# A change to a kernel

A Trainium2 kernel in raw Bass. Each change is traced through the code before it is run; then its result is given, and at the end why.

## The inputs

From the reference program:

~~~python
D_MODEL = 1024
BATCH = 1
SEQ = 128
DEPTH = 2
DEC_BATCH = 1
DEC_SEQ = 512
PAST_LEN = 128
GRID_W = 64
N_ATT_LAYERS = (DEPTH + 1) // 2
N_SSD_LAYERS = DEPTH // 2
EPS = 1e-6
MIX_W = D_MODEL
DA_HEADS = 4
DA_HD = 64
DA_QK_W = DA_HEADS * 2 * DA_HD
DA_V_W = DA_HEADS * 2 * DA_HD
POOL_W = MIX_W - DA_V_W
POOL_WINDOWS = (2, 4, 8, 16)
POOL_GROUPS = 4
POOL_GC = POOL_W // POOL_GROUPS
ATT_IN_W = 2 * DA_QK_W + DA_V_W + POOL_W
Q_BLOCK = 128
ROPE_THETA = 10000.0
ROPE_NF = DA_HD // 4
SSD_DI = 2 * D_MODEL
SSD_HEADDIM = 64
SSD_HEADS = SSD_DI // SSD_HEADDIM
SSD_GROUPS = 4
SSD_STATE = 128
SSD_CONV = 3
SSD_CHUNK = 128
SSD_XBC_W = SSD_DI + 2 * SSD_GROUPS * SSD_STATE
SSD_IN_W = SSD_DI + SSD_XBC_W + 2 * SSD_HEADS
D_FF = 2816
FFN_CONV = 3
kernel_name = "hybrid_diffusion_diffattn_pool_ssd_step"
~~~

The reference program's inputs, by name, type and shape:

~~~text
x_prompt: float32 [1, 128, 1024]
x_sample: float32 [1, 512, 1024]
cache_k: float32 [1, 1, 128, 4, 2, 64]
cache_v: float32 [1, 1, 128, 4, 128]
state_ssm_fwd: float32 [1, 1, 32, 64, 128]
state_ssm_bwd: float32 [1, 1, 32, 64, 128]
c: float32 [1, 1024]
c_ctx: float32 [1024]
ada_w: float32 [2, 1024, 6144]
ada_b: float32 [2, 6144]
norm_mix_g: float32 [2, 1024]
norm_ffn_g: float32 [2, 1024]
att_w_in: float32 [1, 1024, 2048]
att_lambda: float32 [1, 4, 64]
att_subln_g: float32 [1, 128]
pool_w: float32 [1, 4, 128, 128]
pool_scale: float32 [1, 512]
att_w_out: float32 [1, 1024, 1024]
ssd_w_in: float32 [1, 1024, 5184]
ssd_conv_w: float32 [1, 3, 3072]
ssd_conv_b: float32 [1, 3072]
ssd_dt_bias: float32 [1, 2, 32]
ssd_a_log: float32 [1, 2, 32]
ssd_d: float32 [1, 32]
ssd_norm_g: float32 [1, 2048]
ssd_w_out: float32 [1, 2048, 1024]
ffn_w_up: float32 [2, 1024, 5632]
ffn_conv_w: float32 [2, 3, 5632]
ffn_conv_b: float32 [2, 5632]
ffn_w_down: float32 [2, 2816, 1024]
final_norm_g: float32 [1024]
~~~

## The kernel

This version passes the check below. Parts that the changes do not touch are left out, as marked.

~~~python
import math
from contextlib import ExitStack
import numpy as np
import concourse.bass as bass
from concourse import mybir
F32 = mybir.dt.float32
F32R = mybir.dt.float32r
ALU = mybir.AluOpType
ACT = mybir.ActivationFunctionType
AXX = mybir.AxisListType.X
P = 128
D = 1024
KD = D // P
NP_, NS = 128, 512
W = NP_ + 1 + NS + 1
# ... lines 16 to 22 left out
FF = 2816
# ... lines 24 to 27 left out
GH = 8
# ... lines 29 to 35 left out
T_F1 = T_O + 16
# ... lines 37 to 42 stand in the diff
              ("ada_b", 96), ("ssd_norm_g", 16), ("ssd_conv_w", 72), ("ssd_conv_b", 24), ("ffn_conv_w", 264),
              ("ffn_conv_b", 88))
PARAM_AT = {}
# ... lines 46 to 53 left out
    after = {}
# ... lines 55 to 108 left out
def ssd_schedule():
    after = {}
    def put(e, q, *ev):
        after.setdefault((e, q), []).append(ev)
    for g in range(GROUPS):
# ... lines 114 to 122 left out
        for c in range(CHUNKS):
            at = (3, 6, 10, 13, 16)[c]
# ... lines 125 to 153 left out
class Steps:
    def __init__(self, eng, sem):
        self.eng, self.sem, self.n, self.off = eng, sem, 0, 0
    def __call__(self, instruction):
        instruction.then_inc(self.sem, 1)
        self.n += 1
    def wait(self):
        self.eng.wait_ge(self.sem, self.off + self.n)
    def turn(self, i, per):
        self.mark, self.per, self.off = self.n, per, i * per
    def leave(self, turns):
        assert self.n - self.mark == self.per, (self.n - self.mark, self.per)
        self.n, self.off = self.mark + turns * self.per, 0
def bc(ap, at, n):
    shape = list(ap.shape)
    return ap.unsqueeze(at).broadcast_to(shape[:at] + [n] + shape[at:])
def build(nc, A, O):
    with ExitStack() as ctx:
        base = -(-nc.sbuf_base // 32) * 32
        top = [base]
        def at(name, shape, dt, offset):
            t = nc.alloc_sbuf_tensor_at(name, shape, dt, offset=offset)
            return t, offset + -(-4 * int(np.prod(shape[1:])) // 32) * 32
# ... lines 177 to 183 stand in the diff
                assert here[0] <= end, (name, here[0])
                return t
            return alloc
# ... lines 187 to 190 left out
        pmat = fixed("pmat", [P, 4, P])
        wdt_hi = fixed("wdt_hi", [P, KD, 64], F32R)
# ... lines 193 to 200 stand in the diff
        dtb_bc = fixed("dtb_bc", [P, 64])
        a_bc = fixed("a_bc", [P, 64])
        d_bc = fixed("d_bc", [P, 32])
# ... lines 204 to 206 left out
        y_hi, _ = at("y_hi", [P, 2 * KD, W], F32R, h_at)
        g_at = top[0]
        g_hi = fixed("g_hi", [P, KD, W], F32R)
        g_lo = fixed("g_lo", [P, KD, W], F32R)
# ... lines 211 to 221 stand in the diff
        a = phase(rest_at)
        sq = [a(f"sq{i}", [P, W]) for i in range(2)]
        diag = a("diag", [P, CHUNKS, P])
# ... lines 225 to 231 stand in the diff
        for _i in range(2):
            a(f"_padt{_i}", [P, W])
        x_in = a("x_in", [P, CHUNKS, D])
# ... lines 235 to 240 stand in the diff
        fg_bc = a("fg_bc", [P, D])
        y_out = [a(f"y_out{i}", [P, D]) for i in range(2)]
        a = phase(x_at)
        rope = a("rope", [P, 2, NS])
        inv_n = a("inv_n", [P, NP_ + NS])
# ... lines 246 to 293 left out
        def bank(b, n=512, o=0):
            return ps[:, 512 * b + o:512 * b + o + n]
        def sem(name):
# ... lines 297 to 303 stand in the diff
            "x_spilled", "x_back", "rope_in", "ck_dma", "cv_dma0", "cv_dma1"))
        inv_in = sem("inv_in")
        k_stored, v_stored, acs_stored, st_in_dma, st_stored, fg_in = (sem(n) for n in (
            "k_stored", "v_stored", "acs_stored", "st_in_dma", "st_stored", "fg_in"))
        R_in, R_used = [sem("R_in0"), sem("R_in1")], sem("R_used")
        w_hi_done, w_split, mm_done = sem("w_hi_done"), sem("w_split"), sem("mm_done")
        acc_free_dve, acc_free_act = sem("acc_free_dve"), sem("acc_free_act")
        dve_step, act_step = sem("dve_step"), sem("act_step")
# ... lines 312 to 318 stand in the diff
        qkv_raw, q_roped, k_roped, v_done, smax, pexp, att_a = (sem(n) for n in (
            "qkv_raw", "q_roped", "k_roped", "v_done", "smax", "pexp", "att_a"))
        aT_done, o_copied, o_sqd, o_ms, o_root, o_dg, o_n, o_hi, pool_in, pool_y, pool_hi, g_ready = (sem(n) for n in (
            "aT_done", "o_copied", "o_sqd", "o_ms", "o_root", "o_dg", "o_n", "o_hi", "pool_in", "pool_y", "pool_hi",
            "mix_ready"))
        ffn_id, ffn_silu, hm_done, ffn_hi, f_ready = (sem(n) for n in ("ffn_id", "ffn_silu", "hm_done", "ffn_hi",
                                                                       "ffn_ready"))
        dt_mm, dt_xb, dt_exp, da_done, acs_mm, acs_done, tot_w, acs_exp, wst_done, acsT_ps, acsT_done = (
            sem(n) for n in ("dt_mm", "dt_xb", "dt_exp", "da_done", "acs_mm", "acs_done", "tot_w", "acs_exp",
                             "wst_done", "acsT_ps", "acsT_done"))
        ssd_mm, ssd_free_act, ssd_free_dve = sem("ssd_mm"), sem("ssd_free_act"), sem("ssd_free_dve")
        conv_id, conv_silu, zs_done, tok_done, xw_done, st_done, seg_done, seg_exp, cbm_done, W_done, y_done = (
            sem(n) for n in ("conv_id", "conv_silu", "zs_done", "tok_done", "xw_done", "st_done", "seg_done",
                             "seg_exp", "cbm_done", "W_done", "y_done"))
        st_copied, yg_done = sem("st_copied"), sem("yg_done")
        yn_hi, y_ready, y_sqd, y_ss, yr_ms, yr_root, yr_dg, yr_rb, yr_done = (sem(n) for n in (
            "yn_hi", "y_ready", "y_sqd", "y_ss", "yr_ms", "yr_root", "yr_dg", "yr_rb", "yr_done"))
        fin_ps, fin_y, so_x, da_read, pmat_in = sem("fin_ps"), sem("fin_y"), sem("so_x"), sem("da_read"), sem("pmat_in")
        y_stored = [sem("y_stored0"), sem("y_stored1")]
# ... lines 338 to 373 left out
        w_ao = A["att_w_out"][0].rearrange(kp, p=P)
        w_ssd = A["ssd_w_in"][0].rearrange(kp, p=P)
        w_so = A["ssd_w_out"][0].rearrange(kp, p=P)
# ... lines 377 to 383 stand in the diff
                n = 0
                srcs = {
                    "c_ctx": A["c_ctx"].rearrange("(r c) -> r c", c=P), "c": A["c"].rearrange("o (r c) -> (o r) c", c=P),
# ... lines 387 to 406 left out
            def ada(s):
                l, c0 = divmod(s * 256, 6 * D)
                src = w_ada[l][:, :, c0:c0 + 256]
                if s < 8:
                    if s >= 5:
# ... lines 412 to 420 stand in the diff
            def load(slot, t, src, k=KD):
# ... lines 422 to 427 stand in the diff
                src = A["x_prompt"][0] if c == 0 else A["x_sample"][0, (c - 1) * P:c * P, :]
# ... lines 429 to 431 left out
            sp.dma_start(lam_in[:, :, :], A["att_lambda"][0].partition_broadcast(P)).then_inc(bcast_in, 16)
# ... lines 433 to 436 left out
            sp.dma_start(d_bc[:, :], A["ssd_d"][0].partition_broadcast(P)).then_inc(bcast_in, 16)
            sp.dma_start(pmat[:, :, :], A["pool_w"][0].rearrange("g c d -> c g d")).then_inc(pmat_in, 16)
# ... lines 439 to 447 stand in the diff
            sp.dma_start(rope[:, :, :], A["tables"][:, 4 * P:4 * P + 2 * NS].rearrange("p (a b) -> p a b", a=2)
                         ).then_inc(rope_in, 16)
            sp.dma_start(ck_in[:, :, :], A["cache_k"][0, 0].rearrange("t h c d -> t h (c d)")).then_inc(ck_dma, 16)
            sp.dma_start(inv_n[:, :], A["inv_n"][0].partition_broadcast(P)).then_inc(inv_in, 16)
            for h in range(2):
# ... lines 453 to 460 stand in the diff
                    sp.dma_start(O["new_cache_v"][0, 0, :, h, :], v_tok[h % 2][:, 0, :]).then_inc(v_stored, 16)
# ... lines 462 to 464 left out
                if t in (9, 12):
                    h = 2 + (t - 9) // 3
                    sp.wait_ge(*att_end(("PV", h - 2, 4)))
                    sp.dma_start(v_tok[h % 2][:, CHUNKS, :], A["cache_v"][0, 0, :, h, :]
# ... lines 469 to 476 stand in the diff
                    sp.wait_ge(*att_end(("trk", 3)))
                    sp.dma_start(O["new_cache_k"][0, 0, :, 3, :, :].rearrange("t c d -> t (c d)"), k_out[:, :]
                                 ).then_inc(k_stored, 16)
                if t > 16:
                    sp.wait_ge(pool_y, t - 16)
                    sp.dma_start(inv_n[:, :], A["inv_n"][t - 16].partition_broadcast(P)).then_inc(inv_in, 16)
            sp.wait_ge(g_ready, 8)
# ... lines 484 to 494 stand in the diff
                    def two_pairs(i):
                        for j in range(2):
# ... lines 497 to 527 stand in the diff
            def row_loads(n, d_):
# ... lines 529 to 541 left out
            def state_stores(g):
                for d_, name in enumerate(("new_state_fwd", "new_state_bwd")):
                    dst = O[name][0, 0, g * GH:(g + 1) * GH].rearrange("(q r) p n -> (r p) q n", r=2)
                    sp.wait_ge(*ssd_end(("stT", g, d_)))
                    sp.dma_start(dst, st_out[:, :, :]).then_inc(st_stored, 16)
# ... lines 547 to 584 left out
            for c in range(CHUNKS):
                dst = O["y_prompt"][0] if c == 0 else O["y_sample"][0, (c - 1) * P:c * P, :]
# ... lines 587 to 594 left out
        def _(pool):
            nc.gpsimd.memset(ones[:, :], 1.0).then_inc(ones_done, 1)
            def split(j, t, i, k):
# ... lines 598 to 607 left out
                nc.gpsimd.tensor_tensor(w_lo[j % 2][:, 0:k, :], raw[j][:, 0:k, :], w_hi[j % 2][:, 0:k, :].bitcast(F32),
                                        ALU.subtract).then_inc(w_split, 1)
# ... lines 610 to 618 left out
        def _(pe):
            mm, tr = nc.tensor.matmul, nc.tensor.transpose
# ... lines 621 to 630 left out
            def begin(t, a_):
                pe.wait_ge(w_split, t + 1)
                if isinstance(a_, int):
                    if a_ >= 2:
# ... lines 635 to 653 stand in the diff
                    ins = mm(bank(7, 1, c), buf[:, chunk_col(c):chunk_col(c) + P], ones[:, 0:1],
                             start=isinstance(m, int) and m == 0 and c == 0,
                             stop=isinstance(m, int) and m == 7 and c == CHUNKS - 1, skip_group_check=True)
                ins.then_inc(ss_done, 1)
            def rb(src, pair=4):
                mm(bank(pair, P), ones[:, :], src[:, 0, :], start=True, stop=True)
                return mm(bank(pair + 1), ones[:, :], src[:, 1:CHUNKS, :], start=True, stop=True)
# ... lines 661 to 673 stand in the diff
            for k in range(KD):
# ... lines 675 to 682 left out
                    ss(0, k - 1, sq[(k - 1) % 2])
# ... lines 684 to 697 stand in the diff
                if kind == "mm":
                    _, t, q = ev
# ... lines 700 to 702 left out
                        pe.wait_ge(x_spilled, 16)
# ... lines 704 to 711 stand in the diff
# ... lines 712 to 743 left out
                elif kind == "T":
                    _, h, j = ev
# ... lines 746 to 750 left out
                elif kind == "PV":
                    _, h, j = ev
# ... lines 753 to 779 left out
            def out_tile(m, slot, t, n, ready=None):
                begin(t, m + A_B if isinstance(m, int) else None)
                steps(t, slot, slot, g_hi, g_lo, range(KD), ready=ready).then_inc(mm_done, 1)
            def mix_wait(k):
# ... lines 784 to 803 stand in the diff
                            pe.wait_ge(acc_free_dve, dve_accs(ap) + 2 * i + half - 2)
# ... lines 805 to 817 stand in the diff
# ... lines 818 to 820 left out
                            ready = (lambda k: pe.wait_ge(f_ready, FT * l + m0 + k + 1)) if peeled and half == 0 else None
# ... lines 822 to 854 left out
            for ev in SSD:
                kind = ev[0]
                if kind == "mm":
                    _, e, q = ev
# ... lines 859 to 1006 left out
        def _(act):
# ... lines 1008 to 1011 left out
# ... lines 1012 to 1017 stand in the diff
                act.wait_ge(xt_ps, k + 1)
                b = 4 if k % 2 == 0 else 2
                A_(xT[:, k, 0:NP_], bank(b, P), ACT.Copy)
                A_(xT[:, k, S0:S0 + NS], bank(b + 1), ACT.Copy).then_inc(xt_done, 1)
# ... lines 1022 to 1025 left out
            def norm(n):
# ... lines 1027 to 1029 left out
                for k in range(KD):
                    act.wait_ge(t_done, 8 * n + k + 1)
# ... lines 1032 to 1037 stand in the diff
            act.wait_ge(bcast_in, 64)
# ... lines 1039 to 1044 left out
            for ev in ATT:
                kind = ev[0]
                if kind == "mm":
                    _, t, q = ev
                    if q == 3 and t < 12:
# ... lines 1050 to 1059 left out
                        A_((q_raw, k_raw, v_raw)[i][:, :], acc(t % 2), ACT.Copy).then_inc(acc_free_act, 1)
# ... lines 1061 to 1074 left out
                elif kind == "S":
                    _, h, j = ev
# ... lines 1077 to 1086 left out
                elif kind == "T":
                    _, h, j = ev
# ... lines 1089 to 1091 left out
                elif kind == "PV":
                    _, h, j = ev
# ... lines 1094 to 1096 left out
                    col = chunk_col(j)
                    A_(o_sb[:, col:col + P], bank(b, P), ACT.Copy).then_inc(att_free_act, 1)
# ... lines 1099 to 1105 left out
                elif kind == "rbO":
                    h = ev[1]
                    act.wait_ge(*att_end(ev))
                    A_(g_hi[:, h, :], o_nrm[:, :], ACT.Copy).then_inc(o_hi, 1)
                elif kind == "pool":
                    g = ev[1]
                    act.wait_ge(*att_end(ev))
                    A_(g_hi[:, 4 + g, :], pmul[:, :], ACT.Copy).then_inc(pool_hi, 1)
            def square(n, m, free, buf):
                act.wait_ge(*free)
                act.wait_ge(ss_done, m + (8 * n - 1))
                A_(buf[:, :], xT_at(m), ACT.Square).then_inc(sq_ready, 1)
            def xT_at(m):
# ... lines 1119 to 1124 stand in the diff
                return par[:, bass.ds(row, 1)] if not isinstance(row, int) else par[:, row:row + 1]
            def ffn(l, t0, a0):
                wc, bcol = PARAM_AT["ffn_conv_w"] + l * 132, PARAM_AT["ffn_conv_b"] + l * 44
                n_ = 2 * l + 1
# ... lines 1129 to 1136 stand in the diff
                                if isinstance(i, int) and f0 == 0:
                                    pass
                                else:
                                    act.wait_ge(ffn_silu, i + f0)
                            elif not (isinstance(i, int) and f0 == 0):
                                act.wait_ge(hm_done, i + f0)
                            A_(buf[:, :], acc(half), ACT.Identity, bias=taps_of("", m + bcol),
                               scale=taps_of("", m + (wc + 44))).then_inc(ffn_id, 1)
                        act.wait_ge(acc_free_dve, 2 * i + dve_accs(ap))
                        A_(sg[:, :], cg[:, :], ACT.Silu).then_inc(ffn_silu, 1)
# ... lines 1147 to 1155 stand in the diff
                            for half in range(2):
# ... lines 1157 to 1173 left out
            A_(acsT[:, 0:512], ps[0:64, 512 * 6:512 * 7], ACT.Copy).then_inc(acsT_done, 1)
            A_(acsT[:, 512:640], ps[0:64, 512 * 7:512 * 7 + P], ACT.Copy).then_inc(acsT_done, 1)
# ... lines 1176 to 1183 left out
            for ev in SSD:
                kind = ev[0]
                if kind == "mm":
                    _, e, q = ev
# ... lines 1188 to 1201 left out
                    buf = conv_buf(e)
# ... lines 1203 to 1208 left out
                if kind in ("trB", "trx"):
                    for i in range(2):
                        b = ssd_wait(ev + (i,))
                        cs = slice(1, CHUNKS) if i == 0 else slice(0, 1)
                        dst = b_tok[g % 2][:, cs, :] if kind == "trB" else \
# ... lines 1214 to 1265 left out
        def _(dve):
            tt, ts, stt, cp = nc.vector.tensor_tensor, nc.vector.tensor_scalar, nc.vector.scalar_tensor_tensor, \
# ... lines 1268 to 1280 left out
            dve.wait_ge(par_ps, 1)
# ... lines 1282 to 1294 stand in the diff
                name = "norm_mix_g" if n % 2 == 0 else "norm_ffn_g"
# ... lines 1296 to 1298 left out
            def inv_root(n):
                dve.wait_ge(ss_done, 8 * n + 8)
                ts(small[:, 0:5], bank(7, 5), 1.0 / D, EPS, ALU.mult, ALU.add).then_inc(ms_done, 1)
# ... lines 1302 to 1304 left out
            def norm(n):
                inv_root(n)
                tt(diag[:, :, :], bc(ident, 1, CHUNKS), bc(small[:, 48:53], 2, P), ALU.mult).then_inc(diag_done, 1)
# ... lines 1308 to 1315 left out
                for k in range(KD):
# ... lines 1317 to 1322 left out
                        (step(ins) if s_ == 0 else ins.then_inc(t_done, 1))
# ... lines 1324 to 1332 stand in the diff
            step.wait()
# ... lines 1334 to 1340 stand in the diff
            norm(0)
# ... lines 1342 to 1361 left out
            for ev in ATT:
                kind = ev[0]
                if kind == "mm":
# ... lines 1365 to 1372 stand in the diff
                        src = acc(t % 2)
# ... lines 1374 to 1376 left out
                        cp(pb[0][:, 152:152 + NS], src[:, S0:S0 + NS]).then_inc(acc_free_dve, 1)
                        dve.wait_ge(acc_free_dve, dve_accs(t))
                        s_, lo_ = pb[0], 0
                        for d_ in range(g + 1):
# ... lines 1381 to 1383 left out
                            dst = pb[1 + d_ % 2]
# ... lines 1385 to 1387 left out
                            s_, lo_ = dst, nlo
# ... lines 1389 to 1424 left out
                elif kind == "S":
                    _, h, j = ev
# ... lines 1427 to 1434 left out
                elif kind == "T":
                    _, h, j = ev
# ... lines 1437 to 1461 left out
                elif kind == "rbO":
# ... lines 1463 to 1471 left out
                    tt(g_lo[:, h, :], o_nrm[:, :], f32(g_hi[:, h, :]), ALU.subtract).then_inc(g_ready, 1)
                elif kind == "pool":
# ... lines 1474 to 1480 left out
                    tt(g_lo[:, 4 + g, :], pmul[:, :], f32(g_hi[:, 4 + g, :]), ALU.subtract).then_inc(g_ready, 1)
            def col(t_, m):
                return t_[:, m, :] if isinstance(m, int) else t_[:, bass.ds(m, 1), :]
            def residual(l, j, m, slot):
                for s_, cols in RANGES:
                    if isinstance(m, int):
                        x_, gate = xT[:, m, cols], modc(l, j, m, s_)
                    else:
                        x_ = xT[:, bass.ds(m, 1), cols]
                        gate = mod[:, bass.ds(m + (l * 48 + j * 8), 1), s_:s_ + 1]
                    ins = stt(x_, acc(slot)[:, cols], gate, x_, ALU.mult, ALU.add)
# ... lines 1492 to 1504 stand in the diff
                wc = PARAM_AT["ffn_conv_w"] + l * 132
                n_ = 2 * l + 1
# ... lines 1507 to 1518 stand in the diff
                            step(stt(buf[:, 1:W], src[:, 0:W - 1], pcol_at(m + wc), buf[:, 1:W], ALU.mult, ALU.add))
# ... lines 1520 to 1529 stand in the diff
                        dve.wait_ge(acc_free_dve, 2 * i + (dve_accs(ap) + 1))
# ... lines 1531 to 1541 stand in the diff
                            dve.wait_ge(mm_done, 2 * i + (td + half + 1))
# ... lines 1543 to 1556 left out
            tt(c64(dt_x), c64(bank(7, 320)), bc(dtb_bc[:, :], 1, CHUNKS), ALU.add).then_inc(dt_xb, 1)
# ... lines 1558 to 1596 left out
            for ev in SSD:
                kind = ev[0]
                if kind == "mm":
                    _, e, q = ev
# ... lines 1601 to 1604 left out
                    buf = bT[g % 2] if i == 0 else cT[g % 2] if i == 1 else cx
# ... lines 1606 to 1608 left out
                    row = PARAM_AT["ssd_conv_w"] + m
# ... lines 1610 to 1681 left out
                elif kind == "yT":
# ... lines 1683 to 1685 left out
                    dst = yg[:, 4 * g:4 * g + 4, chunk_col(c):chunk_col(c) + P]
# ... lines 1687 to 1702 left out
            def so_residual(i):
                for half in range(2):
                    m = 2 * i + half
                    dve.wait_ge(mm_done, 4 * i + (T_O + 2 * half + 2))
                    buf = tn[half]
# ... lines 1708 to 1735 left out
_INS = ["x_prompt", "x_sample", "cache_k", "cache_v", "state_ssm_fwd", "state_ssm_bwd", "c", "c_ctx", "ada_w",
# ... lines 1737 to 1742 left out
def tables():
# ... lines 1744 to 1758 left out
    inv_n = np.zeros((4, NP_ + NS), np.float32)
    for g, w in enumerate(POOL_WINDOWS):
        for at, n in ((0, NP_), (NP_, NS)):
# ... lines 1762 to 1774 stand in the diff
    for name, shape in _OUTS:
        O[name] = nc.dram_tensor(f"out_{name}", shape, F32, kind="ExternalOutput").ap()
# ... lines 1777 to 1779 left out
~~~

## The check

Each version is built for the chip and then run in the instruction-level simulator with its race detector on. The run must end, and the outputs must be finite and agree with the reference within bounds. A version can fail by a data race, a semaphore race, a deadlock, NaN or inf, wrong values, a read of memory that it has not written, or a refusal by the build. The simulator fills memory that was never written with NaN and refuses most reads of bytes that still belong to an earlier tile.

## Change 1, to the kernel above

~~~diff
--- before.py
+++ after.py
@@ -37,6 +37,7 @@
 T_END = T_F1 + FFN_TILES
 A_B, A_E, A_O = T_B, T_E, T_O
 A_F1 = A_O + 8
+END = 229344
 def chunk_col(c):
     return 0 if c == 0 else S0 + (c - 1) * P
 PARAM_ROWS = (("c_ctx", 8), ("c", 8), ("norm_mix_g", 16), ("norm_ffn_g", 16), ("pool_scale", 4), ("att_subln_g", 1),
@@ -177,7 +178,7 @@
         def fixed(name, shape, dt=F32):
             t, top[0] = at(name, shape, dt, top[0])
             return t
-        def phase(start, end=229344):
+        def phase(start, end=END):
             here = [start]
             def alloc(name, shape, dt=F32):
                 t, here[0] = at(name, shape, dt, here[0])
@@ -193,8 +194,9 @@
         wdt_lo = fixed("wdt_lo", [P, KD, 64], F32R)
         early_end = top[0]
         ones = fixed("ones", [P, P])
+        pick = fixed("pick", [P, 8])
         par = fixed("par", [P, N_PARAM])
-        svec = fixed("svec", [P, KD, 2])
+        svec4 = fixed("svec4", [P, KD, 4], F32R)
         mod = fixed("mod", [P, 96, 2])
         gain1 = fixed("gain1", [P, 4, KD, 2])
         small = fixed("small", [P, 64])
@@ -211,11 +213,15 @@
         yg, _ = at("yg", [P, 2 * KD, W], F32, g_at)
         y_lo, _ = at("y_lo", [P, 2 * KD, W], F32R, g_at)
         ada0 = [at(f"ada0_{i}", [P, KD, 2 * P], F32, g_at + i * KD * 2 * P * 4)[0] for i in range(5)]
+        ada0_lo = [at(f"ada0_lo{i}", [P, KD, 2 * P], F32R, g_at + i * KD * 2 * P * 4)[0] for i in range(5)]
         raw = [fixed(f"raw{i}", [P, KD, P]) for i in range(4)]
         w_hi = [fixed(f"w_hi{i}", [P, KD, P], F32R) for i in range(2)]
         w_lo = [fixed(f"w_lo{i}", [P, KD, P], F32R) for i in range(2)]
         ada_at = top[0]
-        ada1 = fixed("ada1", [P, KD, 2 * P])
+        ada_size = KD * 2 * P * 4
+        ada1 = [fixed("ada1_0", [P, KD, 2 * P]), at("ada1_1", [P, KD, 2 * P], F32, END - 3 * ada_size)[0]]
+        ada1_lo = [at(f"ada1_lo{i}", [P, KD, 2 * P], F32R, (ada_at, END - 3 * ada_size)[i])[0] for i in range(2)]
+        ada_hi = [at(f"ada_hi{i}", [P, KD, 2 * P], F32R, END - (2 - i) * ada_size)[0] for i in range(2)]
         x_at = top[0]
         xT = fixed("xT", [P, KD, W])
         rest_at = top[0]
@@ -225,7 +231,8 @@
         tn = [a(f"tn{i}", [P, W]) for i in range(2)]
         cg, cv, sg, hm = (a(n, [P, W]) for n in ("cg", "cv", "sg", "hm"))
         rbs = a("rbs", [P, W])
-        a = phase(rest_at)
+        ada_row = [a(f"ada_row{i}", [P, 2 * P]) for i in range(2)]
+        a = phase(rest_at, END - 2 * ada_size)
         for _i in range(2):
             a(f"_pad{_i}", [P, W])
         a("_pad_d", [P, CHUNKS, P])
@@ -235,6 +242,7 @@
         par_in = a("par_in", [P, PARAM_TILES, P])
         wdt = a("wdt", [P, KD, 64])
         lam_in = a("lam_in", [P, 4, HD])
+        svec = a("svec", [P, KD, 2])
         a = phase(rest_at)
         a("_pad2", [P, 2 * W])
         a("_pad3", [P, CHUNKS, P])
@@ -297,7 +305,7 @@
             return ctx.enter_context(nc.semaphore(name))
         raw_in = [sem(f"raw_in{i}") for i in range(4)]
         ada0_in = [sem(f"ada0_in{i}") for i in range(5)]
-        ada1_in = sem("ada1_in")
+        ada1_in = [sem("ada1_in0"), sem("ada1_in1")]
         consts_in, par_dma, x_dma, bcast_in, wdt_in, ones_done = (sem(n) for n in
                                                        ("consts_in", "par_dma", "x_dma", "bcast_in", "wdt_in", "ones_done"))
         x_spilled, x_back, rope_in, ck_dma, cv_dma0, cv_dma1 = (sem(n) for n in (
@@ -312,7 +320,8 @@
         par_ps, par_done, svec_done, memset_done, xt_ps, xt_done, wdt_hi_done, lam_e = (sem(n) for n in (
             "par_ps", "par_done", "svec_done", "memset_done", "xt_ps", "xt_done", "wdt_hi_done", "lam_e"))
         abc_done, lam_s = sem("abc_done"), sem("lam_s")
-        ada_mm, mod_done = sem("ada_mm"), sem("mod_done")
+        ada_hi_done, ada_split, ada_mm, ada_rows, ada_cols, mod_done = (sem(n) for n in (
+            "ada_hi_done", "ada_split", "ada_mm", "ada_rows", "ada_cols", "mod_done"))
         sq_ready, ss_done, ms_done, root_done, diag_done, rb_done, t_done, h_hi_done, h_ready = (sem(n) for n in (
             "sq_ready", "ss_done", "ms_done", "root_done", "diag_done", "rb_done", "t_done", "h_hi_done", "h_ready"))
         att_mm, att_free_act, att_free_dve = sem("att_mm"), sem("att_free_act"), sem("att_free_dve")
@@ -377,7 +386,19 @@
         w_up = [A["ffn_w_up"][l].rearrange(kp, p=P) for l in range(2)]
         w_dn = [A["ffn_w_down"][l].rearrange(kp, p=P) for l in range(2)]
         w_ada = [A["ada_w"][l].rearrange(kp, p=P) for l in range(2)]
-        ADA_A, ADA_B, ADA_F = 8, 11, 20
+        ADA_F = 20
+        ADA_B = ((8, 9), (10, 11), (12, 13), (14, 15), (16,), (17,), (18,), (19,))
+        ADA_PAIRS = (8, 6, 0)
+        def ada_bufs(s, half=None):
+            j = s % 2 if half is None else half
+            if half is None and s < 8:
+                return ada0[s % 5], ada_hi[j], ada0_lo[s % 5], tn[j]
+            return ada1[j], ada_hi[j], ada1_lo[j], ada_row[j]
+        def ada_landed(s, half=None):
+            if half is None and s < 8:
+                return ada0_in[s % 5], 16 * (s // 5 + 1)
+            return (ada1_in[s % 2], 16 * ((s - 8) // 2 + 1)) if half is None else \
+                (ada1_in[half], 8 * (s + (2 - half)) - 64)
         @block.sync
         def _(sp):
             def param_rows():
@@ -412,9 +433,9 @@
                         sp.wait_ge(ada_mm, s - 4)
                     sp.dma_start(ada0[s % 5][:, :, :], src).then_inc(ada0_in[s % 5], 16)
                 else:
-                    if s > 8:
-                        sp.wait_ge(ada_mm, s)
-                    sp.dma_start(ada1[:, :, :], src).then_inc(ada1_in, 16)
+                    if s > 9:
+                        sp.wait_ge(ada_mm, s - 1)
+                    sp.dma_start(ada1[s % 2][:, :, :], src).then_inc(ada1_in[s % 2], 16)
             def weight(t, src, k):
                 if not (isinstance(t, int) and t < 4):
                     sp.wait_ge(w_split, t - 3)
@@ -422,6 +443,7 @@
                 weight(t, src, k)
                 sp.dma_start(raw[slot][:, 0:k, :], src).then_inc(raw_in[slot], 16)
             sp.dma_start(consts[:, :], A["tables"][:, 0:4 * P]).then_inc(consts_in, 16)
+            sp.dma_start(pick[0:4, 0:2], A["pick"]).then_inc(consts_in, 16)
             assert param_rows() == N_PAR_DMA
             ada(0)
             for c in range(CHUNKS):
@@ -439,9 +461,8 @@
             sp.dma_start(wdt[:, :, :], w_ssd[:, :, DI + 3072:DI + 3072 + 64]).then_inc(wdt_in, 16)
             for t in range(4):
                 load(t, t, w_att[:, :, att_col(t):att_col(t) + P])
-            for s in range(5, 8):
+            for s in range(5, 9):
                 ada(s)
-            ada(8)
             sp.wait_ge(h_ready, 8)
             sp.dma_start(scr_x, xT[:, :, :]).then_inc(x_spilled, 16)
             sp.wait_ge(x_spilled, 16)
@@ -453,8 +474,6 @@
                 sp.dma_start(v_tok[h][:, CHUNKS, :], A["cache_v"][0, 0, :, h, :]).then_inc((cv_dma0, cv_dma1)[h], 16)
             for t in range(4, 16):
                 load(t % 4, t, w_att[:, :, att_col(t):att_col(t) + P])
-                if t < 6:
-                    ada(t + 5)
                 if t % 3 == 2 and t < 14:
                     h = t // 3 - 1
                     sp.wait_ge(*att_end(("trv", h)))
@@ -469,8 +488,6 @@
                                  ).then_inc((cv_dma0, cv_dma1)[h % 2], 16)
             for t in range(16, 20):
                 load(t % 4, t, w_ao[:, :, (t - 16) * P:(t - 15) * P])
-                if t == 16:
-                    ada(ADA_B)
                 if t == 17:
                     sp.wait_ge(*att_end(("trv", 3)))
                     sp.dma_start(O["new_cache_v"][0, 0, :, 3, :], v_tok[1][:, 0, :]).then_inc(v_stored, 16)
@@ -484,11 +501,13 @@
             sp.wait_ge(k_stored, 64)
             sp.wait_ge(v_stored, 64)
             sp.dma_start(xT[:, :, :], scr_x).then_inc(x_back, 16)
+            ada(9)
             for t in range(20, 24):
                 load(t % 4, t, w_ao[:, :, (t - 16) * P:(t - 15) * P])
-                ada(ADA_B + t - 19)
-            for s in range(5, 9):
-                ada(ADA_B + s)
+                if t > 20:
+                    ada(2 * t - 32)
+                    ada(2 * t - 31)
+            ada(16)
             def ffn(l, t0):
                 for p, (m0, n) in enumerate(PARTS):
                     first = 2 * m0 + 8 * p + t0
@@ -497,31 +516,27 @@
                             for half in range(2):
                                 col = half * FF + m0 * P + (2 * i + j) * P
                                 load(2 * j + half, first + 4 * i + 2 * j + half, w_up[l][:, :, bass.ds(col, P)])
-                            if l == 0:
-                                for rep in range(2 if p == 2 else 1):
-                                    yield_ada(p, i, j, rep)
-                    def yield_ada(p, i, j, rep):
-                        if p < 2:
-                            s = ADA_F + 8 * p + 2 * i + j
-                        else:
-                            s = ADA_F + 16 + 4 * i + 2 * j + rep
-                        sp.wait_ge(ada_mm, s)
-                        c0 = (s - 24) * 256
-                        sp.dma_start(ada1[:, :, :], w_ada[1][:, :, bass.ds(c0, 256)]).then_inc(ada1_in, 16)
-                    if l == 0 and p == 0:
-                        for i in range(4):
-                            for j in range(2):
-                                for half in range(2):
-                                    col = half * FF + (2 * i + j) * P
-                                    load(2 * j + half, first + 4 * i + 2 * j + half, w_up[l][:, :, col:col + P])
-                                ada(ADA_F + 2 * i + j)
+                    if l == 0 and p < 2:
+                        for i in range(2 * n):
+                            col = (i % 2) * FF + (m0 + i // 2) * P
+                            load(i % 4, first + i, w_up[l][:, :, col:col + P])
+                            if p == 0:
+                                ada(17 + i)
+                            elif 5 <= i < 15:
+                                ada(33 + i)
                     else:
                         with sp.Fori(0, n // 2) as i:
                             two_pairs(i)
                     down = first + 2 * n
-                    with sp.Fori(0, 2) as i:
-                        for j in range(4):
-                            load(j, down + 4 * i + j, w_dn[l][:, m0:m0 + n, bass.ds((4 * i + j) * P, P)], n)
+                    if l == 0 and p == 0:
+                        for i in range(8):
+                            load(i % 4, down + i, w_dn[l][:, m0:m0 + n, i * P:(i + 1) * P], n)
+                            if i < 5:
+                                ada(33 + i)
+                    else:
+                        with sp.Fori(0, 2) as i:
+                            for j in range(4):
+                                load(j, down + 4 * i + j, w_dn[l][:, m0:m0 + n, bass.ds((4 * i + j) * P, P)], n)
             ffn(0, T_F0)
             sp.wait_ge(h_ready, 24)
             sp.dma_start(scr_x, xT[:, :, :]).then_inc(x_spilled, 16)
@@ -635,19 +650,26 @@
                         pe.wait_ge(*acc_free(a_ - 2))
             def h_wait(n):
                 return lambda k: pe.wait_ge(h_ready, 8 * n + k + 1)
-            def ada_step(s):
-                buf = ada0[s % 5] if isinstance(s, int) and s < 8 else ada1
-                if isinstance(s, int) and s < 8:
-                    pe.wait_ge(ada0_in[s % 5], 16 * (s // 5 + 1))
-                else:
-                    pe.wait_ge(ada1_in, 16 * (s - 7))
+            def ada_step(s, half=None):
+                _, hi, lo, _ = ada_bufs(s, half)
+                pe.wait_ge(ada_split, s + 1)
+                if not (isinstance(s, int) and s == 0):
+                    pe.wait_ge(ada_rows, s)
+                for k in range(KD):
+                    if k:
+                        mm(bank(6, 2 * P)[0:2, :], svec4[:, k, 0:2], lo[:, k, :], start=False, stop=False)
+                    ins = mm(bank(6, 2 * P)[0:4, :], svec4[:, k, :], hi[:, k, :], start=k == 0, stop=k == KD - 1)
+                    if not k:
+                        mm(bank(6, 2 * P)[0:2, :], svec4[:, k, 0:2], lo[:, k, :], start=False, stop=False)
+                ins.then_inc(ada_mm, 1)
+            def ada_turn(s, half=None, b=5):
+                row = ada_bufs(s, half)[3]
+                pe.wait_ge(ada_rows, s + 1)
                 if not (isinstance(s, int) and s == 0):
                     pe.wait_ge(mod_done, s)
                 for j in range(2):
-                    for k in range(KD):
-                        ins = mm(bank(6, 2, 2 * j), buf[:, k, j * P:(j + 1) * P], svec[:, k, :], start=k == 0,
-                                 stop=k == KD - 1)
-                ins.then_inc(ada_mm, 1)
+                    ins = mm(bank(b, 2, 2 * j), row[0:4, j * P:(j + 1) * P], pick[0:4, 0:2], start=True, stop=True)
+                ins.then_inc(ada_cols, 1)
             def ss(n, m, buf):
                 pe.wait_ge(sq_ready, 8 * n + m + 1)
                 for c in range(CHUNKS):
@@ -661,13 +683,12 @@
             def norm_rb(n):
                 pe.wait_ge(diag_done, n + 1)
                 rb(diag).then_inc(rb_done, 1)
-            pe.wait_ge(consts_in, 16)
+            pe.wait_ge(consts_in, 32)
             pe.wait_ge(par_dma, 16 * N_PAR_DMA)
             for i in range(PARAM_TILES):
                 m = min(P, N_PARAM - i * P)
                 ins = tr(bank(4, m, i * P) if i < 4 else bank(5, m), par_in[0:m, i, :], ident[0:m, 0:m])
             ins.then_inc(par_ps, 1)
-            pe.wait_ge(svec_done, 1)
             ada_step(0)
             pe.wait_ge(par_done, 1)
             pe.wait_ge(x_dma, 16 * CHUNKS)
@@ -684,14 +705,14 @@
             ss(0, 7, sq[1])
             for s in range(1, 8):
                 ada_step(s)
+                ada_turn(s - 1, b=0)
+            ada_turn(7, b=0)
             norm_rb(0)
             def att_begin(key):
                 u = ATT_USE[key]
                 if u >= 2:
                     who, n = ATT_END[u - 2]
                     pe.wait_ge(att_free_act if who == "act" else att_free_dve, n)
-                else:
-                    pe.wait_ge(mod_done, ADA_B)
                 return 4 + 2 * (u % 2)
             for ev in ATT:
                 kind = ev[0]
@@ -704,8 +725,6 @@
                     ins = steps(t, t % 2, t % 2, h_hi, h_lo, (2 * q, 2 * q + 1), ready=h_wait(0) if t == 0 else None)
                     if q == 3:
                         ins.then_inc(mm_done, 1)
-                        if t < 3:
-                            ada_step(ADA_A + t)
                     continue
                 if kind == "S":
                     _, h, j = ev
@@ -784,20 +803,21 @@
                 pe.wait_ge(g_ready, 8)
             for m in range(8):
                 out_tile(m, m % 2, T_B + m, 1, mix_wait if m == 0 else None)
-                ada_step(ADA_B + m)
-                if m == 7:
-                    ada_step(ADA_B + 8)
+                for s in ADA_B[m]:
+                    ada_step(s)
+                    if s > 8:
+                        ada_turn(s - 1)
                 if m:
                     ss(1, m - 1, sq[(m - 1) % 2])
+            ada_turn(19)
             ss(1, 7, sq[1])
             norm_rb(1)
             def ffn(l, t0, a0):
                 n_ = 2 * l + 1
                 for p, (m0, n) in enumerate(PARTS):
                     tp, ap = t0 + 2 * m0 + 8 * p, a0 + 2 * m0 + 8 * p
-                    ada0_s = ADA_F + (8 * p if p < 2 else 16)
-                    per = (2 if p == 2 else 1) if l == 0 else 0
-                    def pair(i, peeled):
+                    s0 = ADA_F + 16 * p
+                    def pair(i, peeled, ada):
                         for half in range(2):
                             t = tp + 2 * i + half
                             pe.wait_ge(w_split, t + 1)
@@ -805,13 +825,21 @@
                             steps(t, half, half, h_hi, h_lo, range(KD),
                                   ready=h_wait(n_) if peeled and p == 0 and half == 0 else None
                                   ).then_inc(mm_done, 1)
-                            if per == 2:
-                                ada_step(ada0_s + 2 * i + half)
-                        if per == 1:
-                            ada_step(ada0_s + i)
-                    pair(0, True)
-                    with pe.Fori(1, n) as i:
-                        pair(i, False)
+                            if ada:
+                                s = 2 * i + (s0 + half)
+                                ada_step(s, half)
+                                if not (peeled and s == ADA_F):
+                                    ada_turn(2 * i + (s0 + half - 1), 1 - half)
+                    n_ada = ADA_PAIRS[p] if l == 0 else 0
+                    pair(0, True, n_ada > 0)
+                    if n_ada:
+                        with pe.Fori(1, n_ada) as i:
+                            pair(i, False, True)
+                    if p == 1 and n_ada:
+                        ada_turn(47)
+                    if max(n_ada, 1) < n:
+                        with pe.Fori(max(n_ada, 1), n) as i:
+                            pair(i, False, False)
                     td, ad = tp + 2 * n, ap + 2 * n
                     def down(i, peeled):
                         for half in range(2):
@@ -1012,6 +1040,15 @@
             for s_, name in enumerate(("c_ctx", "c")):
                 ins = A_(svec[:, :, s_], par[:, PARAM_AT[name]:PARAM_AT[name] + KD], ACT.Silu)
             ins.then_inc(svec_done, 1)
+            act.wait_ge(svec_done, 1)
+            A_(svec4[:, :, 0:2], svec[:, :, :], ACT.Copy).then_inc(svec_done, 1)
+            def ada_high(s, half=None):
+                raw_, hi, _, _ = ada_bufs(s, half)
+                act.wait_ge(*ada_landed(s, half))
+                if not (isinstance(s, int) and s < 2):
+                    act.wait_ge(ada_mm, s - 1)
+                A_(hi[:, :, :], raw_[:, :, :], ACT.Copy).then_inc(ada_hi_done, 1)
+            ada_high(0)
             act.wait_ge(memset_done, 1)
             act.wait_ge(ones_done, 1)
             for k in range(KD):
@@ -1032,6 +1069,8 @@
                     for s_, cols in enumerate((slice(0, NP_), slice(S0, S0 + NS))):
                         ins = A_(h_hi[:, k, cols], tn[k % 2][:, cols], ACT.Identity, bias=modc(l, j, k, s_))
                     ins.then_inc(h_hi_done, 1)
+            for s in range(1, 8):
+                ada_high(s)
             act.wait_ge(wdt_in, 16)
             A_(wdt_hi[:, :, :], wdt[:, :, :], ACT.Copy).then_inc(wdt_hi_done, 1)
             norm(0)
@@ -1119,6 +1158,8 @@
                 return xT[:, m, :] if isinstance(m, int) else xT[:, bass.ds(m, 1), :]
             act.wait_ge(x_back, 16)
             for m in range(8):
+                for s in ADA_B[m]:
+                    ada_high(s)
                 square(1, m, (acc_free_dve, dve_accs(A_B + m)), sq[m % 2])
             norm(1)
             def taps_of(name, row):
@@ -1129,8 +1170,10 @@
                 for p, (m0, n) in enumerate(PARTS):
                     tp, ap = t0 + 2 * m0 + 8 * p, a0 + 2 * m0 + 8 * p
                     f0 = FT * l + m0
-                    def pair(i):
+                    def pair(i, ada):
                         for half, buf in enumerate((cg, cv)):
+                            if ada:
+                                ada_high(2 * i + (ADA_F + 16 * p + half), half)
                             act.wait_ge(mm_done, 2 * i + (tp + half + 1))
                             m = i + (m0 + FT * half)
                             if half == 0:
@@ -1147,9 +1190,12 @@
                         act.wait_ge(hm_done, i + (f0 + 1))
                         dst = g_hi[:, i, :] if isinstance(i, int) else g_hi[:, bass.ds(i, 1), :]
                         A_(dst, hm[:, :], ACT.Copy).then_inc(ffn_hi, 1)
-                    pair(0)
-                    with act.Fori(1, n) as i:
-                        pair(i)
+                    n_ada = ADA_PAIRS[p] if l == 0 else 0
+                    pair(0, n_ada > 0)
+                    for lo_, hi_ in ((1, n_ada), (max(n_ada, 1), n)):
+                        if lo_ < hi_:
+                            with act.Fori(lo_, hi_) as i:
+                                pair(i, lo_ < n_ada)
                     if p == 2:
                         ad = ap + 2 * n
                         def down(i):
@@ -1282,13 +1328,20 @@
             step(cp(par[:, 0:512], bank(4)))
             step.wait()
             cp(par[:, 512:N_PARAM], bank(5, N_PARAM - 512)).then_inc(par_done, 1)
-            def mod_evac(s):
+            def ada_low(s, half=None):
+                raw_, hi, lo, _ = ada_bufs(s, half)
+                dve.wait_ge(ada_hi_done, s + 1)
+                tt(lo[:, :, :], raw_[:, :, :], f32(hi[:, :, :]), ALU.subtract).then_inc(ada_split, 1)
+            def ada_row_out(s, half=None):
                 dve.wait_ge(ada_mm, s + 1)
+                cp(ada_bufs(s, half)[3][0:4, 0:2 * P], bank(6, 2 * P)[0:4, :]).then_inc(ada_rows, 1)
+            def mod_evac(s, b=5):
+                dve.wait_ge(ada_cols, s + 1)
                 if isinstance(s, int):
                     dst, bias = mod[:, 2 * s:2 * s + 2, :], par[:, PARAM_AT["ada_b"] + 2 * s:PARAM_AT["ada_b"] + 2 * s + 2]
                 else:
                     dst, bias = mod[:, bass.ds(2 * s, 2), :], par[:, bass.ds(2 * s + PARAM_AT["ada_b"], 2)]
-                tt(dst, bank(6, 4).rearrange("p (a b) -> p a b", b=2), bc(bias, 2, 2), ALU.add).then_inc(mod_done, 1)
+                tt(dst, bank(b, 4).rearrange("p (a b) -> p a b", b=2), bc(bias, 2, 2), ALU.add).then_inc(mod_done, 1)
             def gains(n, after):
                 dve.wait_ge(mod_done, after)
                 l, j = n // 2, 1 + 3 * (n % 2)
@@ -1324,9 +1377,11 @@
                     if k:
                         low(k - 1)
                 low(KD - 1)
-            mod_evac(0)
-            dve.wait_ge(wdt_hi_done, 1)
-            step(tt(wdt_lo[:, :, :], wdt[:, :, :], f32(wdt_hi[:, :, :]), ALU.subtract))
+            dve.wait_ge(svec_done, 2)
+            step(tt(svec4[:, :, 2:4], svec[:, :, :], f32(svec4[:, :, 0:2]), ALU.subtract))
+            ada_low(0)
+            ada_row_out(0)
+            ada_low(1)
             dve.wait_ge(bcast_in, 64)
             step(tt(lam_in[:, 0, :], lam_in[:, 0, :], lam_in[:, 1, :], ALU.mult))
             step(tt(lam_in[:, 2, :], lam_in[:, 2, :], lam_in[:, 3, :], ALU.mult))
@@ -1334,7 +1389,13 @@
             step(nc.vector.tensor_reduce(small[:, 16:17], lam_in[:, 0, :], AXX, ALU.add))
             nc.vector.tensor_reduce(small[:, 17:18], lam_in[:, 2, :], AXX, ALU.add).then_inc(lam_s, 1)
             for s in range(1, 8):
-                mod_evac(s)
+                if s < 7:
+                    ada_low(s + 1)
+                ada_row_out(s)
+                mod_evac(s - 1, 0)
+            mod_evac(7, 0)
+            dve.wait_ge(wdt_hi_done, 1)
+            step(tt(wdt_lo[:, :, :], wdt[:, :, :], f32(wdt_hi[:, :, :]), ALU.subtract))
             gains(0, 8)
             step(ts(small[:, 22:23], pcol("att_subln_g"), 1.0 - LAM_INIT, None, ALU.mult))
             step.wait()
@@ -1365,8 +1426,6 @@
                     _, t, q = ev
                     if q != 3:
                         continue
-                    if t < 3:
-                        mod_evac(ADA_A + t)
                     if t >= 12:
                         g = t - 12
                         dve.wait_ge(mm_done, t + 1)
@@ -1492,13 +1551,15 @@
                     (step(ins) if s_ == 0 else ins.then_inc(acc_free_dve, 1))
             dve.wait_ge(x_back, 16)
             for m in range(8):
+                for s in ADA_B[m]:
+                    ada_low(s)
+                for s in ADA_B[m]:
+                    ada_row_out(s)
+                    if s > 8:
+                        mod_evac(s - 1)
                 dve.wait_ge(mm_done, T_B + m + 1)
-                if m == 0:
-                    mod_evac(ADA_B)
                 residual(0, 2, m, m % 2)
-                if m:
-                    mod_evac(ADA_B + m)
-            mod_evac(ADA_B + 8)
+            mod_evac(19)
             gains(1, 20)
             norm(1)
             def ffn(l, t0, a0):
@@ -1507,12 +1568,13 @@
                 for p, (m0, n) in enumerate(PARTS):
                     tp, ap = t0 + 2 * m0 + 8 * p, a0 + 2 * m0 + 8 * p
                     f0 = FT * l + m0
-                    ada0_s = ADA_F + (8 * p if p < 2 else 16)
-                    per = (2 if p == 2 else 1) if l == 0 else 0
+                    s0 = ADA_F + 16 * p
                     def pcol_at(r):
                         return par[:, r:r + 1] if isinstance(r, int) else par[:, bass.ds(r, 1)]
-                    def pair(i):
+                    def pair(i, ada):
                         for half, buf in enumerate((cg, cv)):
+                            if ada:
+                                ada_low(2 * i + (s0 + half), half)
                             m = i + (m0 + FT * half)
                             dve.wait_ge(ffn_id, 2 * i + (2 * f0 + half + 1))
                             src = acc(half)
@@ -1520,10 +1582,10 @@
                             step.wait()
                             stt(buf[:, 0:W - 1], src[:, 1:W], pcol_at(m + (wc + 88)), buf[:, 0:W - 1], ALU.mult,
                                 ALU.add).then_inc(acc_free_dve, 1)
-                            if per == 2:
-                                mod_evac(2 * i + (ada0_s + half))
-                        if per == 1:
-                            mod_evac(i + ada0_s)
+                            if ada:
+                                ada_row_out(2 * i + (s0 + half), half)
+                                if not (isinstance(i, int) and s0 + half == ADA_F):
+                                    mod_evac(2 * i + (s0 + half - 1))
                         dve.wait_ge(ffn_silu, i + (f0 + 1))
                         if not (isinstance(i, int) and f0 == 0):
                             dve.wait_ge(f_ready, i + f0)
@@ -1531,11 +1593,16 @@
                         tt(hm[:, :], sg[:, :], cv[:, :], ALU.mult).then_inc(hm_done, 1)
                         dve.wait_ge(ffn_hi, i + (f0 + 1))
                         tt(col(g_lo, i), hm[:, :], f32(col(g_hi, i)), ALU.subtract).then_inc(f_ready, 1)
-                    pair(0)
-                    with dve.Fori(1, n) as i:
-                        step.turn(i - 1, 2)
-                        pair(i)
-                    step.leave(n - 1)
+                    n_ada = ADA_PAIRS[p] if l == 0 else 0
+                    pair(0, n_ada > 0)
+                    for lo_, hi_ in ((1, n_ada), (max(n_ada, 1), n)):
+                        if lo_ < hi_:
+                            with dve.Fori(lo_, hi_) as i:
+                                step.turn(i - lo_, 2)
+                                pair(i, lo_ < n_ada)
+                            step.leave(hi_ - lo_)
+                        if p == 1 and n_ada and lo_ == 1:
+                            mod_evac(47)
                     td = tp + 2 * n
                     def down(i):
                         for half in range(2):
@@ -1762,13 +1829,14 @@
             t = np.arange(n)
             inv_n[g, at:at + n] = 1.0 / (np.clip(t + w // 2, 0, n) - np.clip(t - w // 2, 0, n))
     return np.concatenate([eye, le, le.T, rot, np.cos(ang), np.sin(ang)], axis=1).astype(np.float32), inv_n
+PICK = np.array([[1, 0], [0, 1], [1, 0], [0, 1]], np.float32)
 def kernel(**inputs):
     import concourse.bacc as bacc
     from concourse.bass_utils import run_bass_kernel_spmd
     nc = bacc.Bacc("TRN2", target_bir_lowering=False, num_devices=1)
     arrays, A, O = {}, {}, {}
     table, inv_n = tables()
-    for name, a in [(n, inputs[n]) for n in _INS] + [("tables", table), ("inv_n", inv_n)]:
+    for name, a in [(n, inputs[n]) for n in _INS] + [("tables", table), ("inv_n", inv_n), ("pick", PICK)]:
         a = np.ascontiguousarray(a)
         arrays[f"in_{name}"] = a
         A[name] = nc.dram_tensor(f"in_{name}", a.shape, mybir.dt.from_np(a.dtype), kind="ExternalInput").ap()
~~~

### Trace

1. The hunks in order.
   - `END` is named. `pick` and `svec4` become fixed, and `svec` moves to the early phase.
   - In-place `ada0_lo` and `ada1_lo` are added, with a second `ada1` at END-3*8192, two `ada_hi` at END-2*8192 and END-8192, and `ada_row`.
   - `ada1_in` becomes two semaphores. `ada_hi_done`, `ada_split`, `ada_rows` and `ada_cols` are new.
   - SP: `ADA_B` becomes tuples, the buffer and landing helpers are added, `pick` is loaded on `consts_in`, and the ada loads are redistributed over the out tiles and FFN.
   - PE: `ada_step` makes four rows in bank 6. `ada_turn` transposes them into bank 0 or 5. `att_begin` loses its wait.
   - ACT: `svec4` high half and `ada_high`. DVE: `svec4` low half, `ada_low`, `ada_row_out`, `mod_evac` from `ada_cols`, and a new order around the first out tiles.
   - Host: `PICK`, shape [4, 2].

2. Arithmetic. `svec4` columns 0,1 are the high halves and 2,3 the low halves. `hi` multiplies all four and `lo` multiplies 0:2. `pick` adds row 0 to row 2 and row 1 to row 3. The product of both low halves is the only term dropped. The turn gives [128, 2] per j at columns 0:2 and 2:4, matching `bank(b, 4)` viewed as (a b). The values are right.

3. PSUM group. The k=0 `hi` matmul has start=True on [0:4, 256]. Everything else has start=False, with stop on the last `hi`. The Trainium skill's PSUM page gives the bits per quadrant and column, so the [0:2] adds meet set bits. This is sound.

4. Space. From the printed sizes, the FFN phase takes sq 5184, diag 2560, tn 5184, cg..hm 10368, rbs 2592 and rows 2048, about 27.9 KB. `rest_at` is near 160 KB, so it ends below END-24576 = 204768. The early phase takes about 39.1 KB against a limit of 212960. Both fit.

5. Early pipeline, s=0.
   - PE no longer waits `svec_done`. It waits `ada_split` >= 1, which DVE raises after `dve.wait_ge(svec_done, 2)` and after the `svec4` low write on the same FIFO queue.
   - The first `ada_low(0)` waits `ada_hi_done` 1, and ACT has no `ada_mm` wait there.
   - `pick` is covered by `pe.wait_ge(consts_in, 32)`. Other waits on `consts_in` would lie in left-out lines and are not judged.

6. Early loop, s=3. ACT waits `ada_mm` 2 before overwriting `ada_hi[1]`. PE step 1 has then read it, and PE had waited for DVE's split. DVE `row_out(3)` waits `ada_mm` 4, after PE `ada_turn(1)`, so `tn[1]` is free. `ada_step(3)` waits `ada_rows` 3, so bank 6 is drained. At s=7 `mod_evac(7, 0)` ends the loop, and `gains(0, 8)` waits `mod_done` 8. No cycle appears.

7. Does removing `mod_done` from `att_begin` expose bank 6 or bank 0? PE itself waited `ada_rows` 8 in `ada_turn(7)`, and no ada step remains in attention. The first attention matmul waits `h_ready` 1, which DVE raises only after the `gains(0, 8)` wait. Both banks are free.

8. Loads. `ada(8)` uses fresh `ada1[0]`. `ada(9)` follows `g_ready` 8, `k_stored` and `v_stored`. `ada(10)` waits `ada_mm` 9, and `ada(16)` waits 15. FFN part 0 loads 17..32, its down loop 33..37, and part 1 i=5..14 loads 38..47. Consumption is 16 + 12 = 28 steps, 20..47. For s=20 in a loop the landing value is 8*22-64 = 112, equal to 16*7, and s=21 also gives 112. Counts agree.

9. Out tiles, m=0, DVE order with `ADA_B[0] = (8, 9)`: `ada_low(8)`, `ada_low(9)`, `ada_row_out(8)`, `ada_row_out(9)`, `mod_evac(8)`, then `dve.wait_ge(mm_done, T_B + 1)`, then `residual(0, 2, 0, 0)`. `mod_evac(8)` writes `mod[:, 16:18, :]` and increments `mod_done` to 9. The residual's gate is `modc(l, j, m, s_)` at tile 0*48 + 2*8 + 0 = 16, the column just written. Does anything wait for that write?

10. The only wait between them is `mm_done` >= T_B+1. PE raises that at the end of `out_tile(0)`, before it issues `ada_step(8)`, `ada_step(9)` and `ada_turn(8)`. So `mm_done` is upstream of the evacuation and proves nothing about it. `residual` prints no wait of its own before the `stt`. DVE does not wait `mod_done` 9 there.

11. Does queue order suffice? The VectorE page of the Trainium skill states that the drain does not make a same-engine read-after-write safe, and that a per-partition scalar from the op before is read stale without a semaphore. The gate is such a [P, 1] scalar. The kernel itself guards such pairs: `gains` waits `mod_done`, and the FFN taps use `step.wait()`. Before the change, tile 16 came from s=8, evacuated during attention, with many waits between; at m=0 the old code evacuated s=11, which serves tiles 22 and 23. The hazard is new.

12. m=1 reads tile 17, also from s=8. DVE `row_out(11)` waits `ada_mm` 12, and PE step 11 follows `ada_turn(9)`, which waited `mod_done` 9. That write is covered. m=2 reads tile 18 from s=9; DVE's waits through `ada_mm` 14 lie behind PE `ada_turn(11)`, which waited `mod_done` 11. Covered. m=7 reads tile 23 from s=11, also covered. Only m=0 is bare.

13. The FFN loops. DVE `ada_low` precedes the tap, `row_out` and `mod_evac(s-1)` follow, and PE does step then turn. At i=0, half=0, the turn and evac for 19 are skipped on both sides, since both ran before the norm. After pair 5 of part 1, PE turns 47 and DVE evacuates 47 after its loop. Counts match, and bank 5 is free after the norm's broadcast is consumed. No deadlock is found.

14. Ranking. The unordered pair, `mod_evac(8)` writing `mod` tile 16 and the m=0 residual reading it as its scalar, exists on every schedule. It comes before any other doubtful place. A race detector should report it before values are compared. The forecast is a data race in SBUF on `mod`.

Verdict before the run: it fails with a data race (chance of passing: 12 in 100).

### Result

The version failed with a data race.

~~~text
RaceCondition: Single-core race (core 0)
READ(mod_57) without proper synchronization with prior op WRITE(mod_57) which is DVE instruction #367, but this READ is only synchronized with DVE instructions through #365.
Prior Instruction I-13275 : DVE TensorTensor wait:S[ada_cols]>=9 out=[dt.float32@mod_57_set+32:[[192, 128], [1, 4]]] in=[dt.float32@ps_set+2560:[[4096, 128], [1, 4]], dt.float32@par_55_set+69:[[613, 128], [1, 2], [0, 2]]] op=AluOpType.add  update:S[mod_done]++1
Current Instruction I-13277 : DVE TensorScalarPtr wait:S[mm_done]>=17 out=[dt.float32@xT_94_set:[[5136, 128], [1, 128]]] in=[dt.float32@ps_set+190:[[4096, 128], [1, 128]], dt.float32@mod_57_set+32:[[192, 128], [1, 1]], dt.float32@xT_94_set:[[5136, 128], [1, 128]]] op0=AluOpType.mult reverse0=False op1=AluOpType.add reverse1=False apply_transpose=False is_tensor_scalar_addr=False is_scalar_tensor_tensor=True is_tensor_tensor_scan=False negate_second_output=False  update:S[dve_step]++1
~~~

## Trying a fix

Steps 9 to 12 found this fault. DVE TensorTensor I-13275 is `mod_evac(8)`, writing `mod_57` at +32, which is column 16. TensorScalarPtr I-13277 is the m=0 `residual`, reading it as its gate after only `mm_done` >= 17, so `mod_done` >= 9 is missing.

~~~diff
--- before.py
+++ after.py
@@ -1558,4 +1558,5 @@
                     if s > 8:
                         mod_evac(s - 1)
+                dve.wait_ge(mod_done, ADA_B[m][-1])
                 dve.wait_ge(mm_done, T_B + m + 1)
                 residual(0, 2, m, m % 2)
~~~

At tile m the last evacuation issued is `ADA_B[m][-1] - 1`, so `mod_done` reaches exactly `ADA_B[m][-1]`: 9, 11, 13, 15, then 16 to 19. Every counted increment stands earlier on DVE's queue, so the wait adds no cycle and no space. At m=0 it orders both gate columns before both residual reads. The remaining risk is a second fault that the early stop hid in the FFN loops or the later phases, although the printed counts agree. Chance of passing: 80 in 100.

The patched version passed the check.

The run confirms that the patched version passes the check; it was not run on a chip. The patch cures the fault: at m=0 the count 9 is the one `mod_evac(8)` raises. For m=1 to 7 it adds more order than needed, since those gates were already covered, and gives up any start of `residual` before the evacuation just ahead of it completes. The ada redistribution stays whole, and the printed code shows no other place to mend.

## Why change 1 failed

DVE queue order is not synchronization for a write followed by a read. The Trainium skill's VectorE page says that the drain does not make a same-engine read-after-write safe. Only a wait on the producer's own completion, or on something raised after it, or an explicit drain covers the gate.

Before the change, s=8 was evacuated during attention, with many waits in between, and the m=0 trip evacuated s=11, which tile 16 does not use.

A chip would likely be harmed (not run): that page measured a [P, 1] scalar taken from the preceding DVE op as stale.

The trace in hindsight. Steps 9 to 11 decided it. Step 12's cover for tiles 17, 18 and 23 recounts correctly.

Step 6 is false in "At s=7 `mod_evac(7, 0)` ends the loop": the s=7 trip calls `mod_evac(6, 0)`, and `mod_evac(7, 0)` follows the loop. `mod_done` still reaches 8.

Step 4's "`rest_at` is near 160 KB" rests on left-out lines and is too low: `rest_at` is 173440. The pass of the patched version settles, for the check only, the doubts over space, deadlock, bank 6 and the FFN counts. No second fault showed.

To carry over. When a producer is moved next to its consumer on DVE, check that the consumer waits on the producer's own semaphore or on a signal ordered after the producer's completion. A wait on another engine helps only if that engine's signal comes after the producer's completion.
